# Moving the spatial-gating branch of the even mixer into the query up-projection loop

A Trainium2 kernel in Tile, reviewed for correctness before it was run.

## The reference

~~~python
import math
import jax, jax.numpy as jnp
from jax import lax
import numpy as np
D_MODEL = 1024
BATCH = 1
SEQ = 512
DEPTH = 2
GRID_W = 64
CTX_LEN = 256
N_MOD = 9
D_FF = 2816
MACARON = 0.5
A_HEADS = 8
QK_NOPE = 64
QK_ROPE = 32
V_DIM = 64
Q_RANK = 384
KV_RANK = 256
A_WIDTH = A_HEADS * V_DIM
ATTN_SCALE = 1.0 / math.sqrt(QK_NOPE + QK_ROPE)
ROPE_BASE = 10000.0
Q_BLOCK = 128
CHUNK = 128
B_GROUPS = 4
B_GROUP_CH = 128
B_WIDTH = B_GROUPS * B_GROUP_CH
OFF_KV = Q_RANK
OFF_KR = Q_RANK + KV_RANK
OFF_B = OFF_KR + QK_ROPE
IN_E = OFF_B + 2 * B_WIDTH
CONV_W = 31
LN_EPS = 1e-5
RMS_EPS = 1e-6
ALPHA = (2 * DEPTH) ** 0.25
BETA = (8 * DEPTH) ** -0.25
N_EVEN = (DEPTH + 1) // 2
N_ODD = DEPTH // 2
kernel_name = "hybrid_mla_gmlp_conformer_dit"
def layer_norm(x, g, b):
    xf = x.astype(jnp.float32)
    mu = jnp.mean(xf, axis=-1, keepdims=True)
    var = jnp.mean(jnp.square(xf - mu), axis=-1, keepdims=True)
    return ((xf - mu) * lax.rsqrt(var + LN_EPS)).astype(x.dtype) * g + b
def rms_norm(x, g):
    xf = x.astype(jnp.float32)
    return (xf * lax.rsqrt(jnp.mean(xf * xf, axis=-1, keepdims=True) + RMS_EPS)).astype(x.dtype) * g
def adaln(cond, w_mod, b_mod):
    m = jax.nn.silu(cond) @ w_mod + b_mod
    return m.reshape(cond.shape[:-1] + (N_MOD, D_MODEL))
def modulate(h, mod, idx):
    return h * (1 + mod[:, 3 * idx + 1][:, None]) + mod[:, 3 * idx][:, None]
def residual(h, y, mod, idx, g, b, weight):
    return layer_norm(ALPHA * h + weight * mod[:, 3 * idx + 2][:, None] * y, g, b)
def swiglu(h, w13, w2):
    gt, up = jnp.split(h @ w13, 2, axis=-1)
    return (jax.nn.silu(gt) * up) @ w2
def ffn_sublayer(h, mod, idx, w13, w2, g, b):
    return residual(h, swiglu(modulate(h, mod, idx), w13, w2), mod, idx, g, b, MACARON)
def axial_rope(rows, cols):
    half = QK_ROPE // 2
    inv = 1.0 / (ROPE_BASE ** (jnp.arange(0, half, 2, dtype=jnp.float32) / half))
    ang = jnp.concatenate([rows[:, None] * inv, cols[:, None] * inv], axis=-1)
    return jnp.cos(ang), jnp.sin(ang)
def apply_rope(x, cos, sin):
    xp = x.reshape(x.shape[:-1] + (QK_ROPE // 2, 2))
    x0, x1 = xp[..., 0], xp[..., 1]
    extra = (1,) * (x.ndim - 3)
    c = cos.reshape(cos.shape[:1] + extra + cos.shape[1:]).astype(x.dtype)
    s = sin.reshape(sin.shape[:1] + extra + sin.shape[1:]).astype(x.dtype)
    return jnp.stack([x0 * c - x1 * s, x0 * s + x1 * c], axis=-1).reshape(x.shape)
def mla_queries(cq, q_norm_g, w_q_up):
    q = (rms_norm(cq, q_norm_g) @ w_q_up).reshape(cq.shape[:2] + (A_HEADS, QK_NOPE + QK_ROPE))
    return q[..., :QK_NOPE], q[..., QK_NOPE:]
def mla_keys_values(ckv, kv_norm_g, w_kv_up):
    kv = (rms_norm(ckv, kv_norm_g) @ w_kv_up).reshape(ckv.shape[:2] + (A_HEADS, QK_NOPE + V_DIM))
    return kv[..., :QK_NOPE], kv[..., QK_NOPE:]
def mla_attend(q_nope, q_rope, k_nope, k_rope, v):
    s = (jnp.einsum('bqhd,bkhd->bhqk', q_nope, k_nope)
         + jnp.einsum('bqhr,bkr->bhqk', q_rope, k_rope)) * ATTN_SCALE
    p = jax.nn.softmax(s.astype(jnp.float32), axis=-1).astype(v.dtype)
    return jnp.einsum('bhqk,bkhd->bqhd', p, v)
def mla_latent_attention(q_nope, q_rope, k_nope, k_rope, v):
    bn, length = q_nope.shape[:2]
    nb = length // Q_BLOCK
    def to_blocks(t):
        return jnp.moveaxis(t.reshape((bn, nb, Q_BLOCK) + t.shape[2:]), 1, 0)
    out = lax.map(lambda qb: mla_attend(qb[0], qb[1], k_nope, k_rope, v),
                  (to_blocks(q_nope), to_blocks(q_rope)))
    return jnp.moveaxis(out, 0, 1).reshape(bn, length, A_WIDTH)
def spatial_gating(zb, sgu_g, sgu_b, w_s, b_s):
    u, v = jnp.split(jax.nn.gelu(zb, approximate=False), 2, axis=-1)
    v = layer_norm(v, sgu_g, sgu_b)
    bn, length = v.shape[:2]
    vc = v.reshape(bn, length // CHUNK, CHUNK, B_GROUPS, B_GROUP_CH)
    mixed = jnp.einsum('gij,bnjgc->bnigc', w_s, vc) + b_s.T[:, :, None]
    return u * mixed.reshape(bn, length, B_WIDTH)
def even_mixer(h_lat, h_ctx, ctx_out, cos, sin, w_in, q_norm_g, kv_norm_g, w_q_up, w_kv_up,
               sgu_g, sgu_b, w_s, b_s, w_out):
    cq, ckv, kr, zb = jnp.split(h_lat @ w_in, [OFF_KV, OFF_KR, OFF_B], axis=-1)
    if ctx_out:
        cq_c, ckv_c, kr_c, zb_c = jnp.split(h_ctx @ w_in, [OFF_KV, OFF_KR, OFF_B], axis=-1)
    else:
        ckv_c, kr_c = jnp.split(h_ctx @ w_in[:, OFF_KV:OFF_B], [KV_RANK], axis=-1)
    kn_c, v_c = mla_keys_values(ckv_c, kv_norm_g, w_kv_up)
    kn_l, v_l = mla_keys_values(ckv, kv_norm_g, w_kv_up)
    kr_l = apply_rope(kr, cos, sin)
    qn_l, qr_l = mla_queries(cq, q_norm_g, w_q_up)
    qr_l = apply_rope(qr_l, cos, sin)
    k_nope = jnp.concatenate([kn_c, kn_l], axis=1)
    k_rope = jnp.concatenate([kr_c, kr_l], axis=1)
    v_all = jnp.concatenate([v_c, v_l], axis=1)
    a_lat = mla_latent_attention(qn_l, qr_l, k_nope, k_rope, v_all)
    b_lat = spatial_gating(zb, sgu_g, sgu_b, w_s, b_s)
    y_lat = jnp.concatenate([a_lat, b_lat], axis=-1) @ w_out
    if not ctx_out:
        return y_lat, None
    qn_c, qr_c = mla_queries(cq_c, q_norm_g, w_q_up)
    a_ctx = mla_attend(qn_c, qr_c, kn_c, kr_c, v_c).reshape(h_ctx.shape[0], h_ctx.shape[1], A_WIDTH)
    b_ctx = spatial_gating(zb_c, sgu_g, sgu_b, w_s, b_s)
    y_ctx = jnp.concatenate([a_ctx, b_ctx], axis=-1) @ w_out
    return y_lat, y_ctx
def conv_mixer(h, w_pw1, b_pw1, w_dw, b_dw, cg, cb, w_out, b_out):
    a, gt = jnp.split(h @ w_pw1 + b_pw1, 2, axis=-1)
    y = a * jax.nn.sigmoid(gt)
    y = lax.conv_general_dilated(y, w_dw[:, None, :], window_strides=(1,), padding='SAME',
                                 dimension_numbers=('NWC', 'WIO', 'NWC'),
                                 feature_group_count=D_MODEL) + b_dw
    y = jax.nn.silu(layer_norm(y, cg, cb))
    return y @ w_out + b_out
def _ctx_needed(l):
    return any(j % 2 == 0 for j in range(l, DEPTH))
def setup_inputs(seed: int = 0) -> dict:
    key = jax.random.key(seed)
    ks = iter(jax.random.split(key, 40))
    def nrm(shape, s):
        return jax.random.normal(next(ks), shape, jnp.float32) * s
    D = D_MODEL
    kv_scale = jnp.concatenate([jnp.ones((QK_NOPE,), jnp.float32), jnp.full((V_DIM,), BETA, jnp.float32)])
    w_kv_up = (nrm((N_EVEN, KV_RANK, A_HEADS, QK_NOPE + V_DIM), KV_RANK ** -0.5) * kv_scale
               ).reshape(N_EVEN, KV_RANK, A_HEADS * (QK_NOPE + V_DIM))
    return {
        "x": nrm((BATCH, SEQ, D), 1.0),
        "c": nrm((BATCH, D), 1.0),
        "ctx": nrm((BATCH, CTX_LEN, D), 1.0),
        "c_ctx": nrm((D,), 1.0),
        "w_mod": nrm((DEPTH, D, N_MOD * D), 0.5 * D ** -0.5),
        "b_mod": nrm((DEPTH, N_MOD * D), 0.02),
        "ln_g": 1.0 + nrm((DEPTH, 3, D), 0.02),
        "ln_b": nrm((DEPTH, 3, D), 0.02),
        "ffn_w13": nrm((DEPTH, 2, D, 2 * D_FF), D ** -0.5),
        "ffn_w2": nrm((DEPTH, 2, D_FF, D), BETA * D_FF ** -0.5),
        "e_w_in": nrm((N_EVEN, D, IN_E), D ** -0.5),
        "e_q_norm": 1.0 + nrm((N_EVEN, Q_RANK), 0.02),
        "e_kv_norm": 1.0 + nrm((N_EVEN, KV_RANK), 0.02),
        "e_w_q_up": nrm((N_EVEN, Q_RANK, A_HEADS * (QK_NOPE + QK_ROPE)), Q_RANK ** -0.5),
        "e_w_kv_up": w_kv_up,
        "e_sgu_g": 1.0 + nrm((N_EVEN, B_WIDTH), 0.02),
        "e_sgu_b": nrm((N_EVEN, B_WIDTH), 0.02),
        "e_w_s": nrm((N_EVEN, B_GROUPS, CHUNK, CHUNK), CHUNK ** -0.5),
        "e_b_s": 1.0 + nrm((N_EVEN, B_GROUPS, CHUNK), 0.02),
        "e_w_out": nrm((N_EVEN, D, D), BETA * D ** -0.5),
        "o_w_pw1": nrm((N_ODD, D, 2 * D), D ** -0.5),
        "o_b_pw1": nrm((N_ODD, 2 * D), 0.02),
        "o_w_dw": nrm((N_ODD, CONV_W, D), CONV_W ** -0.5),
        "o_b_dw": nrm((N_ODD, D), 0.02),
        "o_ln_g": 1.0 + nrm((N_ODD, D), 0.02),
        "o_ln_b": nrm((N_ODD, D), 0.02),
        "o_w_out": nrm((N_ODD, D, D), BETA * D ** -0.5),
        "o_b_out": nrm((N_ODD, D), 0.02),
    }
def reference(x, c, ctx, c_ctx, w_mod, b_mod, ln_g, ln_b, ffn_w13, ffn_w2,
              e_w_in, e_q_norm, e_kv_norm, e_w_q_up, e_w_kv_up, e_sgu_g, e_sgu_b, e_w_s, e_b_s, e_w_out,
              o_w_pw1, o_b_pw1, o_w_dw, o_b_dw, o_ln_g, o_ln_b, o_w_out, o_b_out):
    length = x.shape[1]
    ROWS = length // GRID_W
    rows = jnp.repeat(jnp.arange(ROWS, dtype=jnp.float32), GRID_W)
    cols = jnp.tile(jnp.arange(GRID_W, dtype=jnp.float32), ROWS)
    cos, sin = axial_rope(rows, cols)
    lat, cx = x, ctx
    for l in range(DEPTH):
        ctx_in = _ctx_needed(l)
        ctx_out = _ctx_needed(l + 1)
        m_lat = adaln(c, w_mod[l], b_mod[l])
        lat = ffn_sublayer(lat, m_lat, 0, ffn_w13[l, 0], ffn_w2[l, 0], ln_g[l, 0], ln_b[l, 0])
        h_lat = modulate(lat, m_lat, 1)
        h_ctx = None
        if ctx_in:
            m_ctx = adaln(c_ctx[None], w_mod[l], b_mod[l])
            cx = ffn_sublayer(cx, m_ctx, 0, ffn_w13[l, 0], ffn_w2[l, 0], ln_g[l, 0], ln_b[l, 0])
            h_ctx = modulate(cx, m_ctx, 1)
        if l % 2 == 0:
            e = l // 2
            y_lat, y_ctx = even_mixer(h_lat, h_ctx, ctx_out, cos, sin, e_w_in[e], e_q_norm[e], e_kv_norm[e],
                                      e_w_q_up[e], e_w_kv_up[e], e_sgu_g[e], e_sgu_b[e], e_w_s[e], e_b_s[e],
                                      e_w_out[e])
        else:
            o = l // 2
            conv_args = (o_w_pw1[o], o_b_pw1[o], o_w_dw[o], o_b_dw[o], o_ln_g[o], o_ln_b[o], o_w_out[o], o_b_out[o])
            y_lat = conv_mixer(h_lat, *conv_args)
            y_ctx = conv_mixer(h_ctx, *conv_args) if ctx_out else None
        lat = residual(lat, y_lat, m_lat, 1, ln_g[l, 1], ln_b[l, 1], 1.0)
        lat = ffn_sublayer(lat, m_lat, 2, ffn_w13[l, 1], ffn_w2[l, 1], ln_g[l, 2], ln_b[l, 2])
        if ctx_out:
            cx = residual(cx, y_ctx, m_ctx, 1, ln_g[l, 1], ln_b[l, 1], 1.0)
            cx = ffn_sublayer(cx, m_ctx, 2, ffn_w13[l, 1], ffn_w2[l, 1], ln_g[l, 2], ln_b[l, 2])
    return lat
_first_inputs = setup_inputs
def setup_inputs(seed=0):
    import zlib
    import numpy as np
    out = dict(_first_inputs(seed))
    spreads = {}
    factors = {'ctx': 8.0,
     'c_ctx': 8.0,
     'b_mod': 5.76,
     'e_q_norm': 8.0,
     'e_kv_norm': 8.0,
     'e_w_q_up': 8.0,
     'e_w_kv_up': 5.114,
     'e_sgu_g': 8.0,
     'e_sgu_b': 8.0,
     'e_b_s': 8.0,
     'o_b_pw1': 8.0,
     'o_b_dw': 8.0,
     'o_ln_g': 8.0,
     'o_ln_b': 8.0,
     'o_b_out': 8.0}
    for name, (base, spread) in spreads.items():
        noise = np.random.default_rng([zlib.crc32(name.encode()), seed]).standard_normal(out[name].shape)
        drawn = base * np.exp(spread * noise) if base else spread * noise
        out[name] = __import__('jax').numpy.asarray(drawn.astype(out[name].dtype))
    for name, factor in factors.items():
        out[name] = (out[name] * factor).astype(out[name].dtype)
    return out
_narrow_inputs = setup_inputs
def setup_inputs(seed=0):
    out = dict(_narrow_inputs(seed))
    wider = {'e_sgu_g': 12.0, 'e_sgu_b': 12.0, 'e_b_s': 12.0, 'o_ln_g': 5.88, 'o_ln_b': 5.64}
    for name, times in wider.items():
        mean = out[name].mean()
        out[name] = (mean + times * (out[name] - mean)).astype(out[name].dtype)
    return out
_drawn_inputs = setup_inputs
def setup_inputs(seed=0):
    import zlib
    import numpy as np
    out = dict(_drawn_inputs(seed))
    spreads = {}
    factors = {}
    for name, (base, spread) in spreads.items():
        noise = np.random.default_rng([zlib.crc32(name.encode()), seed]).standard_normal(out[name].shape)
        drawn = base * np.exp(spread * noise) if base else spread * noise
        out[name] = __import__('jax').numpy.asarray(drawn.astype(out[name].dtype))
    for name, factor in factors.items():
        out[name] = (out[name] * factor).astype(out[name].dtype)
    return out
~~~

## The kernel before

This version passed the check below.

Parts that the change does not touch are left out, as marked.

~~~python
import math
from contextlib import ExitStack
import concourse.bass as bass
import concourse.tile as tile
from concourse import mybir
from concourse._compat import with_exitstack
from concourse.masks import make_identity
F32 = mybir.dt.float32
F32R = mybir.dt.float32r
AF = mybir.ActivationFunctionType
ALU = mybir.AluOpType
AX = mybir.AxisListType
PSUM = bass.MemoryType.PSUM
D = 1024
T = 512
TC = 256
KEYS = T + TC
KD = D // 128
FF = 2816
NF = FF // 128
NT = T // 128
NTC = TC // 128
HEADS = 8
NOPE = 64
ROPE = 32
QK = NOPE + ROPE
QR = 384
KVR = 256
BW = 512
TAPS = 31
HALF = (TAPS - 1) // 2
YP = T // 2 + 16
YR = T // 2 + 12
CONV = "VVTTTTTT"
NTAP = 4
YSLOT = (0, 1, 2, 3, 2, 3, 2, 3)
SHIFT = 16
LN_EPS = 1e-5
RMS_EPS = 1e-6
ALPHA = 4.0 ** 0.25
SCALE = 1.0 / math.sqrt(QK)
class Pair:
    def __init__(self, hi, lo):
        self.hi, self.lo = hi, lo
    def at(self, cols, rows=slice(None)):
        return Pair(self.hi[rows, cols], self.lo[rows, cols])
@with_exitstack
def tile_hybrid_backbone(ctx: ExitStack, tc: tile.TileContext, a: dict, out: bass.AP):
    nc = tc.nc
    const = ctx.enter_context(tc.tile_pool(name="const", bufs=1))
    hpool = ctx.enter_context(tc.tile_pool(name="hpool", bufs=NT))
    bcp = ctx.enter_context(tc.tile_pool(name="bcp", bufs=1))
    actp = ctx.enter_context(tc.tile_pool(name="actp", bufs=22))
    tmp = ctx.enter_context(tc.tile_pool(name="tmp", bufs=3))
    small = ctx.enter_context(tc.tile_pool(name="small", bufs=6))
    def psum_pool(name, bufs=8):
        return tc.tile_pool(name=name, bufs=bufs, space=PSUM, reuse_waits="tile")
    def sb_pool(name, bufs=1, side=None):
        return tc.tile_pool(name=name, bufs=bufs, side=side, reuse_waits="tile")
# ... lines 60 to 69 left out
    def bank(name="bank"):
        return state["ps"].tile([128, 512], F32, tag="bank", name=name)
    const.tile([128, 56], F32, name="fill_c")
    small.tile([128, 32], F32, name="fill_s", bufs=1)
    edge = ctx.enter_context(tc.tile_pool(name="edge", bufs=1, side="right"))
    edge.tile([128, 56], F32, name="fill_e")
    ident = const.tile([128, 128], F32, name="ident")
    make_identity(nc, ident)
    ones_r = const.tile([128, 128], F32R, name="ones_r")
    ones = ones_r.bitcast(F32)
    nc.vector.memset(ones, 1.0)
    neghalf = const.tile([128, 1], F32, name="neghalf")
    nc.vector.memset(neghalf, -0.5)
    def cload(name, shape, src, pool=const):
        t = pool.tile(shape, F32, name=name)
# ... lines 85 to 87 left out
    csil = const.tile([128, 16], F32, name="csil")
    nc.scalar.activation(out=csil, in_=cc, func=AF.Silu)
    cst = tmp.tile([128, 512], F32, tag="tmp", name="cst")[:, :256].rearrange("p (k m) -> p k m", k=8)
# ... lines 91 to 93 left out
    def modcol(l, v, s):
        t = const.tile([128, 8], F32, name=f"m{l}{v}{s}")
# ... lines 96 to 101 left out
    def lncol(w, l, j):
        o = ((w * 2 + l) * 3 + j) * 8
        return cst_["ln_c"][:, o:o + 8]
    def mm3(o, w, x, start, stop):
        nc.tensor.matmul(o, lhsT=w.hi, rhs=x.hi, start=start, stop=False)
        nc.tensor.matmul(o, lhsT=w.hi, rhs=x.lo, start=False, stop=False)
# ... lines 108 to 110 left out
    def weights(src, n=1024, rows=128, gate=None, shift=0):
        wp = state["w"]
        raw = wp.tile([128, 1024], F32, tag="raw", name="raw", bufs=state["nraw"])
# ... lines 114 to 117 left out
        hi = wp.tile([128, 1024 + pad], F32R, tag="whi", name="whi", bufs=state["nw"])[:, shift:1024 + shift]
        lo = wp.tile([128, 1024 + pad], F32R, tag="wlo", name="wlo", bufs=state["nw"])[:, shift:1024 + shift]
# ... lines 120 to 122 left out
    def act_pair():
        return Pair(actp.tile([128, 512], F32R, tag="act", name="ahi"),
                    actp.tile([128, 512], F32R, tag="act", name="alo"))
    def split(src, n=512, rows=128):
        p = act_pair()
        nc.scalar.copy(out=p.hi[:rows, :n], in_=src)
        low(p.lo[:rows, :n], src, p.hi[:rows, :n])
        return p
    def scaled_split(dst, src, g, b, n):
        x = tmp.tile([128, 512], F32, tag="tmp", name="xm")
# ... lines 133 to 135 left out
    def rstd_of(var, eps, scale=1.0):
        ve = small.tile([128, 1], F32, name="ve")
        nc.vector.tensor_scalar(out=ve, in0=var, scalar1=scale, scalar2=eps, op0=ALU.mult, op1=ALU.add)
        r = small.tile([128, 1], F32, name="rstd")
        nc.gpsimd.tensor_tensor(out=r, in0=ve, in1=neghalf, op=ALU.pow)
        return r
    def ln_stats(chunks):
        st = small.tile([128, 12], F32, name="st")
        for i, c in enumerate(chunks):
            nc.vector.bn_stats(out=st[:, 6 * i:6 * i + 6], in_=c)
        mv = small.tile([128, 2], F32, name="mv")
        nc.vector.bn_aggr(out=mv, in_=st[:, :6 * len(chunks)])
        return mv, rstd_of(mv[:, 1:2], LN_EPS)
    def wmod_tile(l, v, k):
        t = state["w"].tile([128, 1024], F32, tag="raw", name="wm", bufs=state["nraw"])
        nc.sync.dma_start(out=t, in_=a["w_mod"][l, k * 128:(k + 1) * 128, v * 1024:(v + 1) * 1024])
        return t
    def mod_first(l, part):
        acc = bank("macc")
        for k in range(KD):
            w = state["acc"].tile([128, 512], F32, tag="hT", name="wm0", bufs=NF)
# ... lines 157 to 163 left out
        rows = tmp.tile([128, 512], F32, tag="tmp", name="mrows")
# ... lines 165 to 174 left out
    def mod_cols_done(l, v, s, acc, box):
# ... lines 176 to 179 left out
        rows = tmp.tile([128, 512], F32, tag="tmp", name="mrow2")
# ... lines 181 to 191 left out
    def mod_gate_done(l, v, s, acc, weight):
        g = bcp.tile([128, 1024], F32, tag="gate", name="gate", bufs=2)
# ... lines 194 to 196 left out
        for hf in range(2):
            p = Pair(*(state["acc"].tile([128, 512], F32R, tag="hT", name="acs", bufs=state["nacc"]) for _ in range(2)))
# ... lines 199 to 211 left out
    def mod_steps(l, v, streams, weight=None):
# ... lines 213 to 216 left out
        def step(k):
            def run():
                w = wmod_tile(l, v, k)
                for s in streams:
                    if k == 0:
                        box[s] = [state["acc"].tile([128, 512], F32, tag="hT", name="acc", bufs=state["nacc"]) for _ in range(2)]
# ... lines 223 to 236 left out
    def ffn_unit(l, j, ft, ws, xT, hT, n, c0, c1, banks=None, ks=range(KD)):
# ... lines 238 to 244 left out
        sg = tmp.tile([128, 512], F32, tag="tmp", name="sg")
        nc.scalar.activation(out=sg[:, :m], in_=gp[:, :m], func=AF.Silu)
        if len(hT) <= ft:
            hT.append(state["acc"].tile([128, n], F32, tag="hT", name="hT", bufs=NF))
# ... lines 249 to 324 left out
    def ln_rows(l, j):
        g = bcp.tile([128, 1024], F32, tag="lng", name="lng")
        b = bcp.tile([128, 1024], F32, tag="lnb", name="lnb")
# ... lines 328 to 331 left out
    def mod_scales(l, j, lm, v, s):
        gp = small.tile([128, 8], F32, name="gp", bufs=4)
        bp = small.tile([128, 8], F32, name="bp", bufs=4)
# ... lines 335 to 339 left out
    def residual(h, l, j, nxt, s, alpha=ALPHA, keep=True):
# ... lines 341 to 343 left out
        def finish(tt, y):
            ht = h[tt]
            for hf in range(2):
                c = slice(hf * 512, (hf + 1) * 512)
                nc.vector.scalar_tensor_tensor(out=ht[:, c], in0=ht[:, c], scalar=alpha, in1=y[hf],
                                               op0=ALU.mult, op1=ALU.add)
            mv, rstd = ln_stats([ht[:, :512], ht[:, 512:]])
            if not keep:
                norm[tt] = [actp.tile([128, 512], F32, tag="act", name="nctx") for _ in range(2)]
                for hf in range(2):
                    nc.vector.tensor_scalar(out=norm[tt][hf], in0=ht[:, hf * 512:(hf + 1) * 512], scalar1=mv[:, 0:1],
                                            scalar2=rstd, op0=ALU.subtract, op1=ALU.mult)
                return
            if nxt:
                nc.vector.tensor_scalar(out=ht, in0=ht, scalar1=mv[:, 0:1], scalar2=rstd,
                                        op0=ALU.subtract, op1=ALU.mult)
                return
            halves = [slice(0, 512), slice(512, 1024)]
            straight = halves if tt == NT - 1 else halves[:1]
            if tt < NT - 1:
                c = halves[1]
                nm = small.tile([128, 1], F32, name="nm")
                nc.gpsimd.tensor_scalar(out=nm, in0=mv[:, 0:1], scalar1=rstd, scalar2=-1.0, op0=ALU.mult, op1=ALU.mult)
                nc.scalar.activation(out=ht[:, c], in_=ht[:, c], func=AF.Identity, scale=rstd, bias=nm)
                nc.gpsimd.tensor_tensor(out=ht[:, c], in0=ht[:, c], in1=rows[0][:, c], op=ALU.mult)
                nc.gpsimd.tensor_tensor(out=ht[:, c], in0=ht[:, c], in1=rows[1][:, c], op=ALU.add)
            for c in straight:
                nc.vector.scalar_tensor_tensor(out=ht[:, c], in0=ht[:, c], scalar=mv[:, 0:1], in1=rows[0][:, c],
                                               op0=ALU.subtract, op1=ALU.mult)
            for c in straight:
                nc.vector.scalar_tensor_tensor(out=ht[:, c], in0=ht[:, c], scalar=rstd, in1=rows[1][:, c],
                                               op0=ALU.mult, op1=ALU.add)
            for c in halves:
                nc.sync.dma_start(out=out[tt * 128:(tt + 1) * 128, c], in_=ht[:, c])
        def affine(ht):
            nc.vector.tensor_tensor(out=ht, in0=ht, in1=rows[0], op=ALU.mult)
            nc.vector.tensor_tensor(out=ht, in0=ht, in1=rows[1], op=ALU.add)
        def turn(tt):
            ht = h[tt]
            if tt % 2 == 0:
                tps.clear()
                tps.update({q: bank("xtp") for q in range(4)})
            for d in range(KD):
                o = (d % 2) * 256 + (tt % 2) * 128
                if keep:
                    src = ht[:, d * 128:(d + 1) * 128]
                else:
                    src = norm[tt][d // 4][:, (d % 4) * 128:(d % 4 + 1) * 128]
                nc.tensor.transpose(tps[d // 2][:, o:o + 128], src, ident)
            if tt % 2 == 1:
                c0 = (tt // 2) * 256
                for d in range(KD):
                    if d not in xT:
                        xT[d] = state["newx"](d)
                    scaled_split(xT[d].at(slice(c0, c0 + 256)), tps[d // 2][:, (d % 2) * 256:(d % 2) * 256 + 256],
                                 gp[:, d:d + 1], bp[:, d:d + 1], 256)
            if keep:
                later.append(lambda: affine(ht))
        return (finish, turn if nxt else None), xT
    def new_lat(d):
        return act_pair()
    psA = psum_pool("psA")
    state["ps"] = psA.__enter__()
    fpool = sb_pool("fpool", side="right")
    state["w"] = fpool.__enter__()
    state["nraw"], state["nw"], state["pad"] = 4, 5, 0
    xfillc = sb_pool("xfill", side="right")
    xfillc.__enter__().tile([128, 48], F32, name="fill_x")
# ... lines 412 to 415 left out
    xraw = [hpool.tile([128, 1024], F32, tag="h", name="xraw") for _ in range(NT)]
    xT = [act_pair() for _ in range(KD)]
    def x_load(q):
        nc.sync.dma_start(out=xraw[q], in_=a["xT"][:, q * 1024:(q + 1) * 1024])
    def x_in(d):
        scaled_split(xT[d].at(slice(0, 512)), xraw[d // 2][:, (d % 2) * 512:(d % 2 + 1) * 512],
                     modc[0, 1, 0][:, d:d + 1], modc[0, 0, 0][:, d:d + 1], 512)
    def steps_of(gen, n):
# ... lines 424 to 431 left out
    x_load(0)
    held.append(ffn_load(0, 0, 0))
    for _ in part:
        pass
    held.append(ffn_load(0, 0, 1))
    part = iter(())
    for p in range(4):
# ... lines 439 to 451 left out
    rope = cload("rope", [128, 2 * NT * 16], a["rope"])
    bs_c = cload("bs_c", [128, 4], a["bs_c"])
    bg = mod_steps(0, 2, (0, 1), 0.5)
    for v in (3, 4):
# ... lines 456 to 459 left out
    def new_ctx(d):
        return Pair(xp.tile([128, 256], F32R, tag="xc", name="xchi", bufs=16),
                    xp.tile([128, 256], F32R, tag="xc", name="xclo", bufs=16))
    h = [hpool.tile([128, 1024], F32, tag="h", name="h") for _ in range(NT)]
    xcT = [new_ctx(d) for d in range(KD)]
    for q in range(2):
        raw = state["w"].tile([128, 1024], F32, tag="raw", name="craw", bufs=state["nraw"])
        nc.sync.dma_start(out=raw, in_=a["ctxT"][:, q * 1024:(q + 1) * 1024])
        for i in range(4):
            d = 4 * q + i
            scaled_split(xcT[d].at(slice(0, 256)), raw[:, i * 256:(i + 1) * 256],
                         modc[0, 1, 1][:, d:d + 1], modc[0, 0, 1][:, d:d + 1], 256)
    for tt in range(NT):
        nc.sync.dma_start(out=h[tt], in_=a["x"][tt * 128:(tt + 1) * 128, :])
    state["newx"] = new_lat
    fin, xT = residual(h, 0, 0, (0, 3), 0)
# ... lines 476 to 481 left out
    hTc = [hp.tile([128, 256], F32, tag="hTc", name="hTc", bufs=NF) for _ in range(NF)]
    ffn_up(0, 0, xcT, TC, hTc, 0, mod_steps(0, 5, (0,), 1.0))
    accc.__exit__(None, None, None)
    hc = [hp.tile([128, 1024], F32, tag="hc", name="hc", bufs=NTC) for _ in range(NTC)]
    for tt in range(NTC):
        nc.sync.dma_start(out=hc[tt], in_=a["ctx"][tt * 128:(tt + 1) * 128, :])
    state["newx"] = new_ctx
    fin, xcT = residual(hc, 0, 0, (0, 3), 1, keep=False)
# ... lines 490 to 493 left out
    u_t = s1.tile([128, 4, 512], F32, name="u_t")
    v_t = s1.tile([128, 4, 512], F32, name="v_t")
    sg_bc = bcp.tile([128, 1024], F32, tag="gate", name="sgu", bufs=2)
    nc.sync.dma_start(out=sg_bc, in_=a["sgu"].broadcast_to([128, 1024]))
    def project_in(src, n, per, streams, evac, ahead=2, mid=None, tail=None):
        loaded = []
        def load(k0):
            if k0 < KD:
                cnt = min(per, KD - k0)
                loaded.append((cnt, weights(src[k0 // per, :, :cnt * n], cnt * n)))
        for i in range(ahead):
            load(i * per)
        if mid:
            with tc.issue_after(state["mm"].ins):
                mid()
        ps = [[bank("win") for _ in range(nt)] for _, nt in streams]
        for k0 in range(0, KD, per):
            load(k0 + ahead * per)
# ... lines 512 to 514 left out
            for kk in range(cnt):
                k = k0 + kk
                for (xs, nt), pp in zip(streams, ps):
                    for tt in range(nt):
                        mm3(pp[tt][:, :n], xs[k].at(slice(tt * 128, (tt + 1) * 128)),
                            w.at(slice(kk * n, (kk + 1) * n)), k == 0, k == KD - 1)
        for si, pp in enumerate(ps):
            for tt, p in enumerate(pp):
                evac(si, tt, p)
    def evac_v(si, tt, p):
        nc.scalar.activation(out=v_t[:, tt, :], in_=p, func=AF.Gelu)
        mv, rstd = ln_stats([v_t[:, tt, :]])
        nc.vector.tensor_scalar(out=v_t[:, tt, :], in0=v_t[:, tt, :], scalar1=mv[:, 0:1], scalar2=rstd,
                                op0=ALU.subtract, op1=ALU.mult)
        nc.vector.tensor_tensor(out=v_t[:, tt, :], in0=v_t[:, tt, :], in1=sg_bc[:, :512], op=ALU.mult)
        nc.vector.tensor_tensor(out=v_t[:, tt, :], in0=v_t[:, tt, :], in1=sg_bc[:, 512:], op=ALU.add)
    def evac_u(si, tt, p):
        nc.scalar.activation(out=u_t[:, tt, :], in_=p, func=AF.Gelu)
    def rms(p, n):
        sq = tmp.tile([128, 512], F32, tag="tmp", name="sq")
        ss = small.tile([128, 1], F32, name="ss")
        nc.scalar.activation(out=sq[:, :n], in_=p[:, :n], func=AF.Square, accum_out=ss)
        return rstd_of(ss, RMS_EPS, 1.0 / n)
    cqn = [s1.tile([128, 384], F32, tag="cqn", name="cqn", bufs=NT) for _ in range(NT)]
# ... lines 539 to 541 left out
    ckvn = [s1.tile([128, 288], F32, tag="ckvn", name="ckvn", bufs=6) for _ in range(6)]
    rope_v = rope.rearrange("p (w t r) -> p w t r", w=2, t=NT)
    def rotate(dst, src, tt, nh):
        cs, sn = (rope_v[:, w, tt:tt + 1, :].broadcast_to([128, nh, 16]) for w in range(2))
        x0, x1 = src[:, :, :, 0], src[:, :, :, 1]
        w_ = tmp.tile([128, 512], F32, tag="tmp", name="rt")[:, :64 * nh].rearrange("p (i h r) -> p i h r", i=4, h=nh)
        for i, (x, f) in enumerate(((x0, cs), (x1, sn), (x0, sn), (x1, cs))):
            nc.vector.tensor_tensor(out=w_[:, i], in0=x, in1=f, op=ALU.mult)
        nc.vector.tensor_tensor(out=dst[:, :, :, 0], in0=w_[:, 0], in1=w_[:, 1], op=ALU.subtract)
        nc.vector.tensor_tensor(out=dst[:, :, :, 1], in0=w_[:, 2], in1=w_[:, 3], op=ALU.add)
    def evac_kv(si, tt, p):
        kt = tt if si == 1 else NTC + tt
# ... lines 554 to 561 left out
    wqp = sb_pool("wqp", side="left")
    wq_ = wqp.__enter__()
    wq = []
    for r in range(3):
        raw = state["w"].tile([128, 1024], F32, tag="raw", name="wqr", bufs=state["nraw"])
        nc.sync.dma_start(out=raw[:, :768], in_=a["w_q_up"][r * 128:(r + 1) * 128, :])
        p = Pair(wq_.tile([128, 768], F32R, name=f"wqhi{r}"), wq_.tile([128, 768], F32R, name=f"wqlo{r}"))
        nc.scalar.copy(out=p.hi, in_=raw[:, :768])
        low(p.lo, raw[:, :768], p.hi)
        wq.append(p)
    lat = (xT, NT)
    project_in(a["w_in_v"], 512, 2, [lat], evac_v)
    project_in(a["w_in_u"], 512, 2, [lat], evac_u)
    project_in(a["w_in_q"], 384, 2, [lat], evac_q, mid=run_pending)
    cqT, ckvT = [], []
    def q_turn():
        for r in range(3):
            tp = bank("cqtp")
            for tt in range(NT):
                nc.tensor.transpose(tp[:, tt * 128:(tt + 1) * 128], cqn[tt][:, r * 128:(r + 1) * 128], ident)
            p = act_pair()
            scaled_split(p.at(slice(0, 512)), tp, qkn_c[:, r:r + 1], 0.0, 512)
            cqT.append(p)
    project_in(a["w_in_kv"], 288, 3, [lat, (xcT, NTC)], evac_kv, tail=q_turn)
    run_later()
    xpoolC.__exit__(None, None, None)
    xfillc.__exit__(None, None, None)
    fpool.__exit__(None, None, None)
    w2c = sb_pool("w2p", side="right")
    state["w"] = w2c.__enter__()
    state["nraw"], state["nw"], state["pad"] = 3, 2, 0
    mqc = sb_pool("mq", side="right")
    mq = mqc.__enter__()
    q_t = [mq.tile([128, 768], F32, tag="q", name="q", bufs=NT) for _ in range(NT)]
    def kv_turn():
        for r in range(2):
            ps_ = []
            for c0, cnt in ((0, 2), (2, 4)):
                tp = bank("kvtp")
                for i in range(cnt):
                    nc.tensor.transpose(tp[:, i * 128:(i + 1) * 128], ckvn[c0 + i][:, r * 128:(r + 1) * 128], ident)
                p = act_pair()
                scaled_split(p.at(slice(0, cnt * 128)), tp[:, :cnt * 128], qkn_c[:, 3 + r:4 + r], 0.0, cnt * 128)
                ps_.append(p)
            ckvT.append(ps_)
    for tt in range(NT):
        for hf in range(2):
            qp = bank("qps")
            for r in range(3):
                mm3(qp[:, :384], cqT[r].at(slice(tt * 128, (tt + 1) * 128)), wq[r].at(slice(hf * 384, (hf + 1) * 384)),
                    r == 0, r == 2)
            nc.scalar.copy(out=q_t[tt][:, hf * 384:(hf + 1) * 384], in_=qp[:, :384])
        qr = q_t[tt].rearrange("p (g e) -> p g e", e=2 * QK)[:, :, NOPE:NOPE + 2 * ROPE]
        qr = qr.rearrange("p g (r x) -> p g r x", x=2)
        for i in range(2):
            rotate(qr[:, :, i * 16:(i + 1) * 16, :], qr[:, :, i * 16:(i + 1) * 16, :], tt, HEADS // 2)
        if tt == 1:
            kv_turn()
    wqp.__exit__(None, None, None)
    m1c = sb_pool("m1", side="right")
    m1 = m1c.__enter__()
    wkn = weights(a["w_kn"])
    wv = weights(a["w_v"])
    kn = [m1.tile([128, KEYS], F32, tag="kn", name="kn", bufs=4) for _ in range(4)]
    for pr in range(4):
        for ci, (c0, n) in enumerate(((0, TC), (TC, T))):
            kp = bank("knp")
            for r in range(2):
                mm3(kp[:, :n], wkn.at(slice(r * 512 + pr * 128, r * 512 + (pr + 1) * 128)),
                    ckvT[r][ci].at(slice(0, n)), r == 0, r == 1)
            nc.scalar.copy(out=kn[pr][:, c0:c0 + n], in_=kp[:, :n])
    vv = []
    for kt in range(6):
        vp = bank("vps")
        ci, i = (0, kt) if kt < 2 else (1, kt - 2)
        for r in range(2):
            mm3(vp, ckvT[r][ci].at(slice(i * 128, (i + 1) * 128)), wv.at(slice(r * 512, (r + 1) * 512)), r == 0, r == 1)
        p = m1.tile([128, 512], F32, tag="v", name="v", bufs=6)
        nc.scalar.copy(out=p, in_=vp)
        vv.append(p)
    krp = []
    for par in range(2):
        tp = [bank("krtp"), bank("krtp")]
        for kt in range(6):
            o = tp[kt // 3][:96, (kt % 3) * 128:(kt % 3 + 1) * 128]
            if par == 0:
                nc.tensor.transpose(o, ckvn[kt][:, 192:288], ident)
            else:
                nc.tensor.transpose(o[:64], ckvn[kt][:, 224:288], ident)
        krp.append(tp)
    kT = [Pair(m1.tile([128, KEYS], F32R, name=f"kThi{i}"), m1.tile([128, KEYS], F32R, name=f"kTlo{i}"))
          for i in range(2)]
    nc.vector.memset(kT[1].hi[0:32, :].bitcast(F32), 0.0)
    nc.vector.memset(kT[1].lo[0:32, :].bitcast(F32), 0.0)
    for par, rows in ((0, slice(64, 96)), (1, slice(32, 64))):
        for c in range(2):
            cs = slice(c * 384, (c + 1) * 384)
            nc.scalar.copy(out=kT[par].hi[rows, cs], in_=krp[par][c][rows, :384])
            low(kT[par].lo[rows, cs], krp[par][c][rows, :384], kT[par].hi[rows, cs])
    wsr = state["w"].tile([128, 1024], F32, tag="raw", name="wsr", bufs=state["nraw"])
    nc.sync.dma_start(out=wsr[:, :512], in_=a["wsT"])
    ws = split(wsr[:, :512])
    vg = []
    for g in range(4):
        src = v_t[:, :, g * 128:(g + 1) * 128]
        p = act_pair()
        nc.scalar.copy(out=p.hi.rearrange("p (n c) -> p n c", n=4), in_=src)
        nc.vector.tensor_tensor(out=p.lo.rearrange("p (n c) -> p n c", n=4), in0=src,
                                in1=p.hi.bitcast(F32).rearrange("p (n c) -> p n c", n=4), op=ALU.subtract)
        vg.append(p)
    for g in range(4):
        mp = bank("mix")
        mm3(mp, ws.at(slice(g * 128, (g + 1) * 128)), vg[g].at(slice(0, 512)), True, True)
        uv = u_t[:, :, g * 128:(g + 1) * 128]
        nc.vector.scalar_tensor_tensor(out=uv, in0=mp.rearrange("p (n c) -> p n c", n=4), scalar=bs_c[:, g:g + 1],
                                       in1=uv, op0=ALU.add, op1=ALU.mult)
    zT = [None] * 8
    for g in range(4):
        tp = bank("btp")
        for n in range(4):
            nc.tensor.transpose(tp[:, n * 128:(n + 1) * 128], u_t[:, n, g * 128:(g + 1) * 128], ident)
        zT[4 + g] = actp.tile([128, 512], F32, tag="act", name="bT")
        nc.scalar.copy(out=zT[4 + g], in_=tp)
    s1c.__exit__(None, None, None)
    s2c = sb_pool("s2", side="left")
    s2 = s2c.__enter__()
    pbuf = [s2.tile([128, KEYS], F32, name=f"P{i}") for i in range(4)]
    psA.__exit__(None, None, None)
    psBc = psum_pool("psB", 4)
    state["ps"] = psBc.__enter__()
    psSc = psum_pool("psS", 2)
    psS = psSc.__enter__()
    for pr in range(4):
        zT[pr] = actp.tile([128, 512], F32, tag="act", name="aT")
    def head(hd):
        k_ = kT[hd % 2]
        rows = slice(0, 64) if hd % 2 == 0 else slice(64, 128)
        nc.scalar.copy(out=k_.hi[rows, :], in_=kn[hd // 2][rows, :])
        low(k_.lo[rows, :], kn[hd // 2][rows, :], k_.hi[rows, :])
        kk = QK if hd % 2 == 0 else 128
        c0 = hd * QK if hd % 2 == 0 else (hd + 1) * QK - 128
        tp = bank("qtp")
        for tt in range(NT):
            nc.tensor.transpose(tp[:kk, tt * 128:(tt + 1) * 128], q_t[tt][:, c0:c0 + kk], ident)
        qp = Pair(s2.tile([128, 512], F32R, tag="qT", name="qThi", bufs=4),
                  s2.tile([128, 512], F32R, tag="qT", name="qTlo", bufs=4))
        nc.scalar.activation(out=qp.hi[:kk, :], in_=tp[:kk, :], func=AF.Copy, scale=SCALE)
        nc.vector.scalar_tensor_tensor(out=qp.lo[:kk, :], in0=tp[:kk, :], scalar=SCALE, in1=qp.hi[:kk, :].bitcast(F32),
                                       op0=ALU.mult, op1=ALU.subtract)
        return k_, qp, kk
    heads, probs, turned = {}, {}, {}
    units = [(2 * pr + par, qh) for pr in range(HEADS // 2) for qh in range(2) for par in range(2)]
    def scores(u):
        hd, qh = units[u]
        if hd not in heads:
            heads[hd] = head(hd)
        k_, qp, kk = heads[hd]
        probs[u] = []
        for i in range(2):
            qt = qh * 2 + i
            sp = psS.tile([128, 1024], F32, tag="S", name="S")
            for c in range(2):
                mm3(sp[:, c * 512:c * 512 + 384], qp.at(slice(qt * 128, (qt + 1) * 128), slice(0, kk)),
                    k_.at(slice(c * 384, (c + 1) * 384), slice(0, kk)), True, True)
            sv = sp.rearrange("p (c k) -> p c k", c=2)[:, :, :384]
            mx = small.tile([128, 1], F32, name="mx")
            nc.vector.tensor_reduce(out=mx, in_=sv, axis=AX.XY, op=ALU.max, negate=True)
            P = pbuf[(2 * u + i) % 4]
            sm = small.tile([128, 1], F32, name="sm")
            nc.scalar.activation(out=P.rearrange("p (c k) -> p c k", c=2), in_=sv, func=AF.Exp,
                                 bias=mx, accum_out=sm)
            rs = small.tile([128, 1], F32, name="rs")
# ... lines 734 to 736 left out
            else:
                nc.vector.tensor_scalar(out=P, in0=P, scalar1=rs, scalar2=None, op0=ALU.mult)
            probs[u].append(P)
    def turn(u):
        pts = [bank("ptp") for _ in range(3)]
        for i, P in enumerate(probs.pop(u)):
            for kt in range(6):
                o = (kt % 2) * 256 + i * 128
                nc.tensor.transpose(pts[kt // 2][:, o:o + 128], P[:, kt * 128:(kt + 1) * 128], ident)
        turned[u] = []
        for t3 in range(3):
            p = s2.tile([128, 512], F32, tag="pT", name="pT", bufs=9)
            if t3 in (1,2):
                nc.vector.tensor_copy(out=p, in_=pts[t3])
            else:
                nc.scalar.copy(out=p, in_=pts[t3])
            turned[u].append(p)
    def values(u):
        pTs = [turned.pop(u + par) for par in range(2)]
        op = bank("pv")
        for kt in range(6):
            c = slice((kt % 2) * 256, (kt % 2) * 256 + 256)
            for par in range(2):
                hd = units[u + par][0]
                nc.tensor.matmul(op[64 * par:64 * par + 64, :256], lhsT=vv[kt][:, hd * 64:(hd + 1) * 64],
                                 rhs=pTs[par][kt // 2][:, c], start=kt == 0, stop=kt == 5)
        qh = units[u][1]
        nc.scalar.copy(out=zT[units[u][0] // 2][:, qh * 256:(qh + 1) * 256], in_=op[:, :256])
    NU = 2 * HEADS
    for u in range(NU + 3):
# ... lines 767 to 787 left out
    def w_out_src(i):
        if i == 2:
            state["w"], state["nraw"], state["nw"], state["pad"] = f2, 4, 6, 4 * SHIFT
        return a["e_w_out"][order[i] * 128:(order[i] + 1) * 128, :]
    proj(8, w_out_src, [zT[i] for i in order], T, range(NT), gates[0, 5, 0], fin)
    w2c.__exit__(None, None, None)
    def ffn(l, j, xT, bg, nxt):
# ... lines 795 to 816 left out
    gb = bcp.tile([128, 1024], F32, tag="gate", name="gb", bufs=2)
    nc.sync.dma_start(out=gb, in_=a["o_b_out"].broadcast_to([128, 1024]))
    first = 2
    yt = cv.tile([128, 4, 1024], F32, name="yt")
# ... lines 821 to 825 left out
    for j in range(8):
        if YSLOT[j] not in ypads:
            yp = ypads[YSLOT[j]] = cva.tile([128, 2 * YP], F32, name=f"yp{YSLOT[j]}")
# ... lines 829 to 835 left out
    def pw_unit(j, ws_, ypad, c0, c1):
        m = c1 - c0
        ap_, gp_ = bank("pw_a"), bank("pw_g")
        for o, w in ((ap_, ws_[0]), (gp_, ws_[1])):
            for k in range(KD):
                mm3(o[:, :m], w.at(slice(k * 128, (k + 1) * 128)), xT[k].at(slice(c0, c1)), k == 0, k == KD - 1)
        sg = tmp.tile([128, 512], F32, tag="tmp", name="sgm")
        nc.scalar.activation(out=sg[:, :m], in_=gp_[:, :m], func=AF.Sigmoid, bias=bp1[:, 8 + j:9 + j])
        if CONV[j] == "V":
            y, pa, ps = ypad[:, HALF + c0:HALF + c1], ap_[:, :m], sg[:, :m]
        else:
            y = ypad.rearrange("p (q v) -> p q v", q=2)[:, :, 8 + c0 // 2:8 + c1 // 2]
            pa, ps = (x[:, :m].rearrange("p (r q) -> p q r", q=2) for x in (ap_, sg))
        nc.vector.scalar_tensor_tensor(out=y, in0=pa, scalar=bp1[:, j:j + 1], in1=ps, op0=ALU.add, op1=ALU.mult)
    def spread(j, ypad, v0=0, v1=YR, y8=None):
        if y8 is None:
            y8 = cva.tile([128, 8, YR], F32, tag="y8", name="y8", bufs=3)
        for g in range(8):
            for b in range(2):
                o = b * (YP - 1) + 1
                src = ypad[16 * g:16 * g + 16]
                src = bass.AP(src.tensor, src.offset + o + v0, [list(src.ap[0]), [1, 4], [1, v1 - v0]])
                nc.sync.dma_start(out=y8[64 * b:64 * b + 64, g, v0:v1], in_=src)
        return y8
    def diag(j):
        wd = [actp.tile([128, 512], F32, tag="act", name="wd").rearrange("p (m c) -> p m c", c=16) for _ in range(2)]
# ... lines 862 to 868 left out
    def conv_unit(j, y8, wd, b0=0, b1=2):
        n = (b1 - b0) * 128
        cp = bank("conv")
        for hf in range(2):
            for w in range(4):
                for g in range(4):
                    x = y8[:, 4 * hf + g, 4 * w + b0 * 128:4 * w + b1 * 128]
                    nc.tensor.matmul(cp[32 * g:32 * g + 32, hf * n:(hf + 1) * n], lhsT=wd[hf][:, 4 * g + w, :], rhs=x,
                                     start=(w == 0), stop=(w == 3))
        for hf in range(2):
# ... lines 879 to 882 left out
    def conv_turn(j, b0=0, b1=2):
        tp = bank("ctp")
        for k in range(2 * b0, 2 * b1):
            nc.tensor.transpose(tp[:, (k - 2 * b0) * 128:(k - 2 * b0 + 1) * 128], ycols(j)[:, k, :], ident)
        if CONV[j] == "V":
            nc.scalar.copy(out=ycols(j)[:, 2 * b0:2 * b1, :],
                           in_=tp[:, :(b1 - b0) * 256].rearrange("p (k c) -> p k c", c=128))
        else:
            for b in range(b0, b1):
                nc.scalar.copy(out=ycols(j)[:, 2 * b:2 * b + 2, :].rearrange("p d (g c) -> p g d c", c=16),
                               in_=tp[:, (b - b0) * 256:(b - b0 + 1) * 256].rearrange("p (g d c) -> p g d c", d=2, c=16))
        conv_stats(j, b0, b1)
    cst4 = []
    chunks = {1: (0, 0, 256), 4: (1, 256, 640), 6: (2, 640, 896), 7: (3, 896, 1024)}
    def conv_stats(j, b0=0, b1=2):
        if j in chunks:
            i, c0, c1 = chunks[j]
            if not cst4:
                t = tmp.tile([128, 512], F32, tag="tmp", name="cst4")
                cst4.extend(t[:, 24 * q:24 * q + 24] for q in range(NT))
                cst4.append(t)
            for tt in range(2 * b0, 2 * b1):
                nc.vector.bn_stats(out=cst4[tt][:, 6 * i:6 * i + 6], in_=yt[:, tt, c0:c1])
    def conv_ln(b):
# ... lines 907 to 910 left out
        nc.vector.tensor_scalar(out=ve, in0=mv.rearrange("p (i s) -> p i s", s=2)[:, :, 1], scalar1=1.0, scalar2=LN_EPS,
                                op0=ALU.mult, op1=ALU.add)
        nc.gpsimd.tensor_tensor(out=r, in0=ve, in1=neghalf.broadcast_to([128, 2]), op=ALU.pow)
        for i in range(2):
            tt = 2 * b + i
            ins = nc.vector.tensor_scalar(out=yt[:, tt, :], in0=yt[:, tt, :], scalar1=mv[:, 2 * i:2 * i + 1],
                                          scalar2=r[:, i:i + 1], op0=ALU.subtract, op1=ALU.mult)
            if tt == 2:
                state["ln"] = ins
    held = [(pw_w(j, SHIFT), ypads[YSLOT[j]]) for j in range(first)]
    for c0 in (0, 256):
        for j in range(first):
            pw_unit(j, held[j][0], held[j][1], c0, c0 + 256)
            run_pending()
    later.append(lambda: nc.vector.tensor_tensor(out=gb, in0=gb, in1=gate5, op=ALU.mult))
    for tt in range(NT):
        later.append(lambda tt=tt: nc.vector.scalar_tensor_tensor(out=h[tt], in0=h[tt], scalar=ALPHA, in1=gb,
                                                                  op0=ALU.mult, op1=ALU.add))
    taps, queue, ready, held_turns, wds = [], [], [], [], {}
    def conv_vector(j, ypad):
        box = []
        def tap(t):
            def run():
                if t == 0:
                    box.append(bank("convd"))
                o, w = box[0], wtap[:, j * TAPS + t:j * TAPS + t + 1]
                if t == 0:
                    nc.vector.tensor_scalar(out=o, in0=ypad[:, 0:T], scalar1=w, scalar2=bdw[:, j:j + 1],
                                            op0=ALU.mult, op1=ALU.add)
                else:
                    nc.vector.scalar_tensor_tensor(out=o, in0=ypad[:, t:t + T], scalar=w, in1=o,
                                                   op0=ALU.mult, op1=ALU.add)
                if t == TAPS - 1:
                    nc.scalar.copy(out=ycols(j).rearrange("p (b d) r -> p b d r", d=2),
                                   in_=o.rearrange("p (b r d) -> p b d r", b=2, d=2))
                    held_turns.append((j,))
# ... lines 947 to 1000 left out
    ycn = [cvb.tile([128, 512], F32, tag="ycn", name="ycn", bufs=8) for _ in range(8)]
# ... lines 1002 to 1015 left out
def _layout(inputs):
# ... lines 1017 to 1059 left out
    colsp = np.tile(np.arange(64, dtype=np.float32), T // 64)
# ... lines 1061 to 1069 left out
    r["eye16"] = np.tile(np.repeat(np.eye(16, dtype=np.float32), 4, axis=0), (2, 1))
# ... lines 1071 to 1076 left out
def kernel(**inputs):
# ... lines 1078 to 1084 left out
    for name, v in _layout(inputs).items():
        arrays[f"in_{name}_dram"] = v
        aps[name] = nc.dram_tensor(f"in_{name}_dram", v.shape, _mybir.dt.from_np(v.dtype), kind="ExternalInput").ap()
    out = nc.dram_tensor("out_0_dram", (T, D), _mybir.dt.float32, kind="ExternalOutput").ap()
# ... lines 1089 to 1093 left out
~~~

## The change

The spatial-gating work (the `wsT` load, the hi/lo splits of `v_t`, the mixing matmuls, the product with `u_t` and the transposes into `zT[4:8]`) is wrapped in a function `gating()`. It is called after the first token tile of the query up-projection, where it used to run just before the attention heads. Its matmuls then run while the vector engine rotates queries and the key/value latents are still waiting to be turned. The arithmetic is unchanged; only its place in the program moves.

~~~diff
--- before.py
+++ after.py
@@ -603,8 +603,33 @@
                 p = act_pair()
                 scaled_split(p.at(slice(0, cnt * 128)), tp[:, :cnt * 128], qkn_c[:, 3 + r:4 + r], 0.0, cnt * 128)
                 ps_.append(p)
             ckvT.append(ps_)
+    zT = [None] * 8
+    def gating():
+        wsr = state["w"].tile([128, 1024], F32, tag="raw", name="wsr", bufs=state["nraw"])
+        nc.sync.dma_start(out=wsr[:, :512], in_=a["wsT"])
+        ws = split(wsr[:, :512])
+        vg = []
+        for g in range(4):
+            src = v_t[:, :, g * 128:(g + 1) * 128]
+            p = act_pair()
+            nc.scalar.copy(out=p.hi.rearrange("p (n c) -> p n c", n=4), in_=src)
+            nc.vector.tensor_tensor(out=p.lo.rearrange("p (n c) -> p n c", n=4), in0=src,
+                                    in1=p.hi.bitcast(F32).rearrange("p (n c) -> p n c", n=4), op=ALU.subtract)
+            vg.append(p)
+        for g in range(4):
+            mp = bank("mix")
+            mm3(mp, ws.at(slice(g * 128, (g + 1) * 128)), vg[g].at(slice(0, 512)), True, True)
+            uv = u_t[:, :, g * 128:(g + 1) * 128]
+            nc.vector.scalar_tensor_tensor(out=uv, in0=mp.rearrange("p (n c) -> p n c", n=4), scalar=bs_c[:, g:g + 1],
+                                           in1=uv, op0=ALU.add, op1=ALU.mult)
+        for g in range(4):
+            tp = bank("btp")
+            for n in range(4):
+                nc.tensor.transpose(tp[:, n * 128:(n + 1) * 128], u_t[:, n, g * 128:(g + 1) * 128], ident)
+            zT[4 + g] = actp.tile([128, 512], F32, tag="act", name="bT")
+            nc.scalar.copy(out=zT[4 + g], in_=tp)
     for tt in range(NT):
         for hf in range(2):
             qp = bank("qps")
             for r in range(3):
@@ -614,8 +639,10 @@
         qr = q_t[tt].rearrange("p (g e) -> p g e", e=2 * QK)[:, :, NOPE:NOPE + 2 * ROPE]
         qr = qr.rearrange("p g (r x) -> p g r x", x=2)
         for i in range(2):
             rotate(qr[:, :, i * 16:(i + 1) * 16, :], qr[:, :, i * 16:(i + 1) * 16, :], tt, HEADS // 2)
+        if tt == 0:
+            gating()
         if tt == 1:
             kv_turn()
     wqp.__exit__(None, None, None)
     m1c = sb_pool("m1", side="right")
@@ -657,32 +684,8 @@
         for c in range(2):
             cs = slice(c * 384, (c + 1) * 384)
             nc.scalar.copy(out=kT[par].hi[rows, cs], in_=krp[par][c][rows, :384])
             low(kT[par].lo[rows, cs], krp[par][c][rows, :384], kT[par].hi[rows, cs])
-    wsr = state["w"].tile([128, 1024], F32, tag="raw", name="wsr", bufs=state["nraw"])
-    nc.sync.dma_start(out=wsr[:, :512], in_=a["wsT"])
-    ws = split(wsr[:, :512])
-    vg = []
-    for g in range(4):
-        src = v_t[:, :, g * 128:(g + 1) * 128]
-        p = act_pair()
-        nc.scalar.copy(out=p.hi.rearrange("p (n c) -> p n c", n=4), in_=src)
-        nc.vector.tensor_tensor(out=p.lo.rearrange("p (n c) -> p n c", n=4), in0=src,
-                                in1=p.hi.bitcast(F32).rearrange("p (n c) -> p n c", n=4), op=ALU.subtract)
-        vg.append(p)
-    for g in range(4):
-        mp = bank("mix")
-        mm3(mp, ws.at(slice(g * 128, (g + 1) * 128)), vg[g].at(slice(0, 512)), True, True)
-        uv = u_t[:, :, g * 128:(g + 1) * 128]
-        nc.vector.scalar_tensor_tensor(out=uv, in0=mp.rearrange("p (n c) -> p n c", n=4), scalar=bs_c[:, g:g + 1],
-                                       in1=uv, op0=ALU.add, op1=ALU.mult)
-    zT = [None] * 8
-    for g in range(4):
-        tp = bank("btp")
-        for n in range(4):
-            nc.tensor.transpose(tp[:, n * 128:(n + 1) * 128], u_t[:, n, g * 128:(g + 1) * 128], ident)
-        zT[4 + g] = actp.tile([128, 512], F32, tag="act", name="bT")
-        nc.scalar.copy(out=zT[4 + g], in_=tp)
     s1c.__exit__(None, None, None)
     s2c = sb_pool("s2", side="left")
     s2 = s2c.__enter__()
     pbuf = [s2.tile([128, KEYS], F32, name=f"P{i}") for i in range(4)]
~~~

## The check

The check is the build for the chip, then a run in the instruction-level simulator with its race detector on. The run must end, and the outputs must be finite and agree with the reference within bounds. The ways it can end:

A. it passes
B. a data race: two accesses to the same memory (SBUF, PSUM or DRAM) that nothing orders, a PSUM bank conflict among them
C. a semaphore race: a wait that different increments can meet, or an increment or clear that is not ordered with a wait and can change what the wait sees
D. deadlock or hang: instructions wait on each other for ever, whether the build finds the cycle, the simulator stops, or the run times out
E. NaN or inf turns up in an output or on the way
F. wrong values: finite, but they differ from the reference by more than the check allows
G. a read of memory that was never written or still holds another tile's data, or an access out of bounds
H. the build refuses the kernel: no space, an operand or instruction that the hardware rules do not allow, or a check of the builder such as low-precision accumulation
I. the chip stops the program with an error

## The review, before the run

The change moves a block without editing its arithmetic. The risks are slot pressure at the new place, operands not yet ready, pool lifetimes, and names that became local.

**Activation slots (`actp`, 22 of tag "act").** This deserves the least trust.
- During the kv projection, `xT` holds 16 slots and `q_turn` adds three `cqT` pairs, 6 more, so the pool is exactly full. That was already so before the change.
- The next first writes used to be `ckvT` (8). They are now `ws` (2), `vg` (8), `bT` (4), then `ckvT` (8).
- `ws` waits for `xT`, whose last readers are kv matmuls earlier in the program. None of them waits on gating.
- With `cqT` still live, `ws` and `vg` bring the count to 16, and `bT` makes 20.
- `ckvT` finds 2 free. The other 6 come from the 10 slots of `ws` and `vg`, which are freed by the `mix` matmuls. Those need only `ws`, `vg` and a bank.
- The dangerous cycle would be `cqT` waiting on later `qps` banks while those wait on `kvtp` banks that wait on `ckvT` slots. Without any `cqT` release, 22 − 6 − 4 = 12 slots remain for the 8 of `ckvT`, so the cycle does not close.
- Afterwards only the four `bT` stay live, and the four `aT` follow as before.

**PSUM banks (`psA`, 8).** Each `mix` bank is drained by `scalar_tensor_tensor` into `u_t`, and each `btp` bank by `nc.scalar.copy`. Neither drain needs a later bank. The four `krtp` banks come later and no longer have gating behind them. `mm3(..., True, True)` opens each mix bank with a start, and the transposes cover all 512 columns.

**Raw weight tiles.** `state["w"] = w2c.__enter__()` and `nraw = 3` are set before the call. The order becomes `wsr`, `wkn`, `wv` where it was `wkn`, `wv`, `wsr`, still three slots. `wsr` is released after `split`. Its DMA into memory formerly held by `fpool` waits on the kv matmuls through Tile's tracking.

**Space.** `wqp` (6 × 3 KiB = 18 KiB per partition) is still open when `wsr` is first taken, and `m1` is not. `m1` needs 12 + 12 + 12 = 36 KiB and already fitted beside `w2p`, `mq` and `s1`. Even if `w2p` got its space only at its first tile, the new moment needs less than the later peak.

**Operand readiness.**
- `v_t` and `u_t` are written by `evac_v` and `evac_u` in the first two `project_in` calls.
- `bs_c` is loaded long before, and `ident` is constant.
- The in-place update `in1=uv, out=uv` precedes the transposes of `u_t`, and Tile tracks both accesses.

**Pool lifetime.** `u_t` and `v_t` live in `s1`, and `s1c.__exit__` still follows their last reader. The last `s1` readers are now the `krtp` transposes of `ckvn`, also before the exit. `s2` reuses that memory with `reuse_waits="tile"`.

**Interference with the loop.** Gating touches none of `q_t`, `cqT`, `wq`, `ckvn` or `kT`. Its loop variables are local, so `tt` is not disturbed. The `rt` tiles of `rotate` and the `xm` tiles of `kv_turn` use tag "tmp"; gating takes none in the visible code.

**Python scope.** `zT = [None] * 8` now stands before the call and is filled by item assignment. The later `zT[pr] = ...` fills entries 0 to 3 and does not overwrite 4 to 7. `ws`, `vg` and `wsr` became local, and no visible later code reads them.

**Engine order and races.** No manual semaphore or critical section is involved, so Tile regenerates all waits for the new order. DVE operands span full partitions from 0. The `mix` operation has only one PSUM input.

**Numerics.** The operands, splits and accumulation order are the same, so values should match the earlier passing version.

The remaining doubt is a slot interaction in code not shown.

Chances: A 91%, B 1%, C 1%, D 4%, E 0.5%, F 1%, G 0.5%, H 1%, I 0%.

Forecast: A

## The result

The version passed the check. It also gave the right result on a Trainium2 chip.

## Which parts matter

Each of these was run through the same check:

- the change without its part at lines 661 to 684 (from `wsr = state["w"].tile([128, 1024], F32, tag="raw", name="wsr", bufs=st`) of the kernel before: gave wrong values ("output 0 (1, 512, 1024): relative error 1.014e+00 (under 2e-2 is asked for); farthest at (0, 274, 104): -5.935310363769531 for 5.4422807693481445")

## Why

The moved block has the same arithmetic. It passes because the new place meets the same conditions as the old one, and because the block runs exactly once.

**Run once.** The gate product is in place: `nc.vector.scalar_tensor_tensor(out=uv, ..., in1=uv, op0=ALU.add, op1=ALU.mult)` reads and overwrites `u_t`. Moving it is safe only if the old copy is deleted.

The run without the deletion shows this. With `gating()` called early and the old block still present, it gave "relative error 1.014e+00". By the code, `v_t` is unchanged, so the second pass forms the same mix and multiplies again, giving u·(mix + b)². The old copy's `zT = [None] * 8` then drops the first four `bT` tiles and refills the entries from the spoiled `u_t`. The run shows wrong values; this path is read from the code.

**Operands.** `u_t` and `v_t` are written by `evac_u` and `evac_v` in the first two `project_in` calls. The block stands after them, and Tile orders the reads. A call placed above `project_in(a["w_in_u"], ...)` would gate data not yet written (not run).

**`actp` slots (22).**
- `xT` (16) and `cqT` (6) fill the pool when the kv projection ends.
- `ws` (2) and `vg` (8) need 10 slots, which come from `xT`. Its last readers, the kv matmuls, are earlier in code.
- The four `bT` bring the count to 6 + 2 + 8 + 4 = 20, so two slots are free for the 8 of `ckvT`.
- The other 6 come from `ws` and `vg`, whose last readers are the `mix` matmuls, also earlier in code.
- `cqT` is read by later `qps` matmuls and need not be released first: 22 − 6 − 4 = 12 covers 8.

A pool small enough to force `ckvT` to wait for `cqT` would put the waiter, at `tt == 1`, before the holder's last readers, at `tt` 2 and 3. That risks a deadlock (not run). The version's own run built and ended, so the slots sufficed. The left-out run, which kept both the early call and the old block, also ended, but its first four `bT` tiles have no reader, so it does not test that they stay held.

**PSUM banks.** Each `mix` bank is drained by the product into `u_t` and each `btp` bank by `nc.scalar.copy(out=zT[4 + g], in_=tp)`. Neither drain waits for a later bank. `mm3(..., True, True)` starts each mix group afresh, so an earlier tile's sum cannot leak in.

**Pools.** `state["w"] = w2c.__enter__()` comes before the call, so `wsr` takes one of the three raw slots there. `s1c.__exit__` still follows every reader of `u_t` and `v_t`. An exit above those reads was not run.

**Names.** `zT = [None] * 8` stands before the call and `gating` only assigns items. Were it only below the call, `gating` would use a name not yet bound and Python would stop the build (not run); a second copy below the call drops the four `bT` entries, as in the left-out run.

**Not settled.** No run isolates the slot order, the bank order or the place of `zT`. Nothing shows whether the move saves time.

## On a chip

The version also gave the right result on a Trainium2 chip, so correctness is not left to the simulator alone. The Trainium skill's PSUM page says that two engines on one bank and quadrant at once raise an error on hardware; the reported chip result shows no such trouble, but how many runs stand behind it is not shown. Whether the new order is faster on the chip rests on nothing shown.

## The review in hindsight

The forecast was right. The deciding step was the `actp` count at the new place: 6 + 2 + 8 + 4 = 20 slots before `ckvT`, and the check that 22 − 6 − 4 = 12 covers its 8 even if no `cqT` slot is released. That rules out the slot cycle which the review named. The check that `zT` is created before the call and filled only by item assignment closed the naming risk.

One gap is real though harmless. The review noted that the in-place update `in1=uv, out=uv` comes before the transposes, but treated it only as an ordering matter. It did not say that the block must therefore run once, which makes the deletion of the old copy a part that correctness hangs on. The run without that deletion gave wrong values. The statement's own text, with `uv` as both input and output, shows this before any run.

## What to carry to other kernels

When a block is moved, look for statements that overwrite one of their own inputs. Unless repeating the statement leaves its result unchanged, such a block must run exactly once, and an old copy left behind can give finite but wrong values with no build error, as the run without the deletion shows.

Then recount each shared tag at the new place, and check that every slot a tile waits for is freed by accesses, reads or writes, that stand earlier in code, or that at least do not themselves wait on that tile, directly or through other instructions or slots.
